# A change to a kernel

A Trainium2 kernel in raw Bass. Each change is traced through the code before it is run; then its result is given, and at the end why.

## The inputs

From the reference program:

~~~python
D_MODEL = 2048
BATCH = 1
SEQ = 256
DEPTH = 1
MIX_WIDTH = D_MODEL
DIFF_WIDTH = MIX_WIDTH // 2
MLA_WIDTH = MIX_WIDTH - DIFF_WIDTH
DIFF_HEAD_DIM = 64
DIFF_V_DIM = 2 * DIFF_HEAD_DIM
DIFF_HEADS = DIFF_WIDTH // DIFF_V_DIM
DIFF_ROT_DIM = DIFF_HEAD_DIM // 4
ROPE_THETA = 500000.0
LAMBDA_INIT_STD = 0.1
MLA_V_DIM = 128
MLA_HEADS = MLA_WIDTH // MLA_V_DIM
MLA_NOPE_DIM = 128
MLA_ROPE_DIM = 64
MLA_ROPE_THETA = 10000.0
Q_LORA_RANK = D_MODEL // 4
KV_LORA_RANK = D_MODEL // 8
D_FF = 4 * D_MODEL
Q_BLOCK = 128
NORM_EPS = 1e-6
N_MOD = 6
DIFF_Q_COLS = DIFF_HEADS * 2 * DIFF_HEAD_DIM
DIFF_K_COLS = DIFF_HEADS * 2 * DIFF_HEAD_DIM
DIFF_V_COLS = DIFF_HEADS * DIFF_V_DIM
IN_COLS = DIFF_Q_COLS + DIFF_K_COLS + DIFF_V_COLS + Q_LORA_RANK + KV_LORA_RANK + MLA_ROPE_DIM
HEAD_DIM = 128
MOBA_HEADS = 8
MOBA_BLOCK = 256
MOBA_TOPK = 3
DSA_HEADS = 8
IDX_HEADS = 16
IDX_DIM = 64
DSA_TOPK_MAX = 256
D_FF_2 = 4 * D_MODEL
ROPE_THETA_2 = 10000.0
Q_CHUNK = 32
RMS_EPS = 1e-6
def setup_inputs(seed=0):
    out = dict(first_inputs(seed))
    for name, value in second_inputs(seed + 1).items():
        if name != "x":
            out[name + "_2"] = value
    return out
def setup_inputs(seed=0):
    import zlib
    import numpy as np
    out = dict(_drawn_inputs(seed))
    spreads = {}
    factors = {'g_norm_mix': 5.476,
     'lambda_q1': 3.966,
     'lambda_k1': 5.527,
     'lambda_q2': 8.0,
     'lambda_k2': 8.0,
     'g_diff_sub': 4.765,
     'g_q_a': 8.0,
     'g_kv_a': 6.742,
     'g_norm_ffn': 2.827,
     'g_pre_mix_2': 2.905,
     'g_post_mix_2': 16.339,
     'g_pre_ffn_2': 49.662,
     'g_post_ffn_2': 89.151}
    for name, (base, spread) in spreads.items():
        noise = np.random.default_rng([zlib.crc32(name.encode()), seed]).standard_normal(out[name].shape)
        drawn = base * np.exp(spread * noise) if base else spread * noise
        out[name] = __import__('jax').numpy.asarray(drawn.astype(out[name].dtype))
    for name, factor in factors.items():
        out[name] = (out[name] * factor).astype(out[name].dtype)
    return out
~~~

## The kernel

This version passes the check below. Parts that the changes do not touch are left out, as marked.

~~~python
from contextlib import ExitStack
import numpy as np
import concourse.bass as bass
from concourse import mybir
ALU = mybir.AluOpType
ACT = mybir.ActivationFunctionType
AX = mybir.AxisListType
F32 = mybir.dt.float32
F32R = mybir.dt.float32r
I32 = mybir.dt.int32
P = 128
D = 2048
S = 256
QT = S // P
KT = D // P
# ... lines 16 to 24 left out
TOPK = S // 4
IDX_SCALE = IDX_DIM ** -0.5 * IDX_HEADS ** -0.5
NEG = -1e30
NEG_INDEX = -3e38
TAKEN = -3.4e38
# ... lines 30 to 33 left out
FULL, HALF = KT // CK, KT // CK // 2
# ... lines 35 to 45 left out
    first, chunk, group = {}, 0, 0
    for name, groups, chunks in phases:
        first[name] = (chunk, group)
        chunk, group = chunk + chunks, group + groups
    first["end"] = (chunk, group)
    return first
def constants():
# ... lines 53 to 72 left out
    causal = np.where(later, np.float32(NEG), np.float32(0))
# ... lines 74 to 97 left out
def build(nc, A, out, at):
# ... lines 99 to 108 left out
    with ctx:
# ... lines 110 to 119 left out
        cross = sb("cross", [P, 4, S])
# ... lines 121 to 128 left out
        tables = sb("tables", [P, 4, S])
        wi = sb("wi", [P, QT, IDX_HEADS])
        top8 = sb("top8", [P, QT, 8])
        work = sb("work", [P, 7, 4 * S])
        with nc.sbuf_tensor("proj", [P, 56, S], F32) as proj:
# ... lines 134 to 136 left out
        ps = ctx.enter_context(nc.psum_tensor("ps", [P, 8, 512], F32))
# ... lines 138 to 163 left out
        MQ, MK, MV, SQ, SK, SV, QI = 0, 8, 16, 24, 32, 40, 48
# ... lines 165 to 177 left out
        ada_used, acc_cleared, seg_reduced, mod_ready = (sem(n) for n in ("ada_used", "acc_cleared", "seg_reduced", "mod_ready"))
# ... lines 179 to 191 left out
        p_turned, pT_ready, pv_done, o_stored = (sem(n) for n in ("p_turned", "pT_ready", "pv_done", "o_stored"))
# ... lines 193 to 202 left out
        KINDS = {"diff": (0, 4), "mla": (4, 2), "moba": (6, 2), "dsa": (8, 2)}
# ... lines 204 to 223 left out
        def _(sp):
# ... lines 225 to 296 left out
            groups(first["v2a"][0], 0, w, 4 * NC, FULL)
            loop("qk2b", w, 6 * NC, 2)
            groups(first["v2b"][0], 0, w, 10 * NC, FULL)
# ... lines 300 to 305 left out
            loop("moba", tiled["w_moba_out_2"], 0, 2, HALF)
            loop("dsa", tiled["w_dsa_out_2"], 0, 2, HALF)
# ... lines 308 to 316 left out
        def _(pool):
            step = [0]
# ... lines 319 to 329 left out
            def link(ins):
                step[0] += 1
                ins.then_inc(pool_step, 1)
                pool.wait_ge(pool_step, step[0])
# ... lines 334 to 341 left out
            for k, inv in enumerate(("inv_m", "inv_d")):
                link(nc.gpsimd.tensor_scalar(ang[0], pos, const(inv), None, ALU.mult))
                for s, lead in enumerate((0.25, 0.0)):
# ... lines 345 to 356 left out
                    pool.wait_ge(pool_step, step[0])
# ... lines 358 to 361 left out
        def _(act):
# ... lines 363 to 369 left out
            def group(n, g, per=FULL, d=0, dg=0, kind="plain", up=0, dup=0, tile=None):
                for c in range(per):
                    split_chunk(n + c + SPLIT, d)
                if kind == "up":
                    act.wait_ge(acts_ready, split0["ffn" if up < 4 * QUARTERS else "preffn"] + 4)
                    act.wait_ge(squared, up + 1 + dup)
                    nc.scalar.activation(f_acts[:, tile, 0:S], cross[:, :, :], ACT.Copy).then_inc(ff_hi, 1)
                if kind == "gate":
                    act.wait_ge(weights_used, n + per + d)
                    act.wait_ge(group_out, g + dg)
                    nc.scalar.activation(cross[:, :, :], out_banks(g), ACT.Exp, scale=-1.0).then_inc(gate_exp, 1)
# ... lines 381 to 404 left out
            def norm_split(name, tile0=0, shift=None):
                tiles, p0 = norm_tiles[name], split0[name]
                for q in range(-(-tiles // 4)):
                    a, b = 4 * q, min(4 * q + 4, tiles)
                    act.wait_ge(normed, p0 + q + 1)
                    if shift is None:
                        nc.scalar.activation(acts[:, tile0 + a:tile0 + b, 0:S], norm_tmp[:, a:b, :], ACT.Copy).then_inc(n_hi, 1)
# ... lines 412 to 430 left out
            nc.scalar.activation(tables[:, :, :], tables[:, :, :], ACT.Sin).then_inc(sin_ready, 1)
# ... lines 432 to 434 left out
            act.wait_ge(mod_ready, 2)
            norm_split("mix", shift=0)
            for phase, groups in (("qk1", 4), ("v1", 2), ("qlat", 1), ("kvlat", 1)):
                n0, g0 = first[phase]
# ... lines 439 to 456 left out
            def attention(kind, q0, v0):
                it0, its = KINDS[kind]
                per = 2 if kind == "diff" else 4
                with act.Fori(it0 + 1, it0 + 1 + its) as step:
                    i = step - (it0 + 1)
                    act.wait_ge(group_out, first["out1" if kind in ("diff", "mla") else "gates"][1])
                    nc.scalar.activation(v_st[:, :, 0:per * P], vtok(v0)[:, :, bass.ds(i * (per * P), per * P)], ACT.Copy)\
                        .then_inc(staged, 1)
                    for t in range(QT):
                        s = ps[:, 2 * t:2 * t + 2, :].rearrange("p b (j n) -> p (b j) n", n=S)
                        if kind in ("moba", "dsa"):
                            s = scores[t]
                        act.wait_ge(neg_max, i * 2 + (2 * it0 + t + 1))
                        for j in range(4):
                            last = nc.scalar.activation(scores[t][:, j, :], s[:, j, :], ACT.Exp, bias=small[:, t, 1, j:j + 1],
                                                        scale=SCALE[kind], accum_out=small[:, t, 2, j:j + 1])
                        last.then_inc(exp_done, 1)
                    for t in range(QT):
                        act.wait_ge(p_turned, i * 2 + (2 * it0 + t + 1))
                        nc.scalar.activation(pT[:, :, 0:per, t * P:(t + 1) * P],
                                             ps[:, 4 + 2 * t:6 + 2 * t, :].rearrange("p k (j n) -> p k j n", n=P)[:, :, 0:per, :],
                                             ACT.Copy).then_inc(pT_ready, 1)
                    act.wait_ge(group_out, first["out1" if kind in ("diff", "mla") else "gates"][1])
                    act.wait_ge(pv_done, step)
                    nc.scalar.activation(proj[:, bass.ds(i * per + q0, per), :],
                                         ps[:, 4:4 + per // 2, :].rearrange("p b (j n) -> p (b j) n", n=S), ACT.Copy).then_inc(o_stored, 1)
            act.wait_ge(mod_ready, 4)
            attention("diff", DQ, DV)
            act.wait_ge(o_stored, 4)
            for h in range(2):
                nc.scalar.activation(work[:, h, :], proj[:, DQ + 4 * h:DQ + 4 * h + 4, :], ACT.Square).then_inc(dn_sq, 1)
            root(head_root, head_mean)
            for h in range(2):
                act.wait_ge(dn_normed, h + 1)
                nc.scalar.activation(acts[:, 4 * h:4 * h + 4, 0:S], work[:, 4 + h, :].rearrange("p (j n) -> p j n", n=S), ACT.Copy).then_inc(dn_hi, 1)
            act.wait_ge(o_split, 1)
            attention("mla", QN, VM)
            def split_o(tile, src, m):
                act.wait_ge(o_stored, m)
# ... lines 496 to 500 left out
            act.wait_ge(mod_ready, 5)
            norm_split("ffn", shift=3)
            def feed_forward(phase, up0, name, src):
                n0, g0 = first[phase]
                def up_groups(n, g, k, dn, dg, dk):
                    with act.Fori(0, 2) as i:
                        for u in range(2):
                            group(n + FULL * u, g + u, FULL, dn + i * (2 * FULL), dg + i * 2, kind="up", up=k + u, dup=dk + i * 2,
                                  tile=bass.ds(i * 8 + 4 * u, 4))
                with act.Fori(0, QUARTERS - 1) as q:
                    up_groups(n0, g0, up0, q * (8 * FULL), q * 8, q * 4)
                    with act.Fori(0, 2) as i:
# ... lines 513 to 516 left out
                squared_groups(phase, name, src, 8 * e + 4)
# ... lines 518 to 523 left out
            act.wait_ge(mod_ready, 9)
            norm_split("premix", shift=6)
            loop("qk2a", 2)
            n0, g0 = first["v2a"]
            for u in range(2):
                group(n0 + FULL * u, g0 + u)
            loop("qk2b", 2)
            for phase, groups in (("v2b", 2), ("qi2", 2), ("ki2", 1)):
                n0, g0 = first[phase]
# ... lines 533 to 546 stand in the diff
            split_o(0, proj[:, MQ:MQ + 8, :], 8)
            split_o(8, proj[:, SQ:SQ + 8, :], 10)
            loop("moba", 2, HALF)
            loop("dsa", 2, HALF)
# ... lines 551 to 559 left out
            act.wait_ge(mod_ready, 11)
# ... lines 561 to 568 left out
        def _(dve):
            links = [0]
            V = nc.vector
            def link(ins):
                links[0] += 1
                ins.then_inc(dve_link, 1)
                dve.wait_ge(dve_link, links[0])
# ... lines 576 to 581 left out
            def start_ada(u, n, d=None):
                acc = ada_acc(n // KT)
                if d is None:
                    col, d = silu[:, n:n + 1], 0
                else:
                    col = silu[:, bass.ds(d * START + n % KT, 1)]
# ... lines 588 to 590 left out
                V.scalar_tensor_tensor(acc, start_ring[u], col, acc, ALU.mult, ALU.add).then_inc(ada_used, ADA)
            def ada(u, n, place, d=0, dcol=None):
                col = n % KT + KT * (n // KT >= N_MOD)
                col = silu[:, bass.ds((d if dcol is None else dcol) + col, 1)]
                part = work[:, bass.ds(place + u, 1), :]
                dve.wait_ge(ada_landed[u], 16 * (n - 2 * KT + 1) + d * 16)
                dve.wait_ge(ada_used, ADA * (n - 1) + u + 1 + d * ADA)
                V.scalar_tensor_tensor(part, ada_ring[u][:, :].unsqueeze(1), col, part, ALU.mult, ALU.add).then_inc(ada_used, 1)
            def clear(k, acc, reduced=0):
                if reduced:
                    dve.wait_ge(seg_reduced, reduced)
                V.memset(ada_acc(acc), 0.0).then_inc(acc_cleared, 1)
                dve.wait_ge(acc_cleared, k + 1)
            def finish(seg):
                dve.wait_ge(seg_reduced, seg + 1)
                b = VEC["b_ada"] + seg * KT
                V.tensor_tensor(mods[:, seg * KT:(seg + 1) * KT], ps[:, 5 + seg % 3, 0:KT], vecs[:, b:b + KT], ALU.add).then_inc(mod_ready, 1)
            def group(n, g, per=FULL, d=0, dg=0, tiles=4, adas=(), out=None, middle=None):
                halves = ADA * len(adas)
                for c in range(per):
                    split_chunk(n + c + SPLIT, d)
                    for h in range(c * halves // per, (c + 1) * halves // per):
                        ada(h % ADA, *adas[h // ADA])
                    if middle is not None and c == MIDDLE:
                        middle()
                dve.wait_ge(weights_used, n + per + d)
                out(out_banks(g, tiles))
            def plain(dst):
                def run(left):
                    V.tensor_copy(dst, left).then_inc(group_out, 1)
                return run
# ... lines 622 to 625 left out
            def residual(tiles, gate):
                def run(left):
                    for j, tile in enumerate(tiles):
                        last = V.scalar_tensor_tensor(xT[:, tile, :], left[:, j, :], mod(gate, tile), xT[:, tile, :], ALU.mult, ALU.add)
                    last.then_inc(group_out, 1)
                return run
            def up(tile, k, dk):
                def run(left):
                    V.tensor_scalar(cross[:, :, :], left, 0.0, None, ALU.max).then_inc(relued, 1)
                    dve.wait_ge(relued, k + 1 + dk)
                    V.tensor_tensor(cross[:, :, :], cross[:, :, :], left, ALU.mult).then_inc(squared, 1)
                    dve.wait_ge(ff_hi, k + 1 + dk)
                    V.tensor_tensor(f_acts[:, tile, S:2 * S], cross[:, :, :], f_acts[:, tile, 0:S].bitcast(F32), ALU.subtract)\
                        .then_inc(group_out, 1)
                return run
            def down(tile):
                def run(left):
                    V.tensor_tensor(y[:, tile, :], y[:, tile, :], left, ALU.add).then_inc(group_out, 1)
                return run
            def gates(tile, k, dk):
                def run(left):
                    dve.wait_ge(gate_exp, k + 1 + dk)
                    V.tensor_scalar(cross[:, :, :], cross[:, :, :], 1.0, None, ALU.add).then_inc(gate_plus, 1)
                    dve.wait_ge(gate_plus, k + 1 + dk)
                    V.reciprocal(proj[:, tile, :], cross[:, :, :]).then_inc(group_out, 1)
                return run
# ... lines 652 to 655 left out
            def add_gated(tile, other, k, dk):
                def run(left):
                    dve.wait_ge(group_out, first["dsa"][1] + k + dk)
                    V.tensor_tensor(cross[:, :, :], proj[:, other, :], left, ALU.mult).then_inc(gated, 1)
                    dve.wait_ge(gated, k + 1 + dk)
                    V.tensor_tensor(proj[:, tile, :], proj[:, tile, :], cross[:, :, :], ALU.add).then_inc(group_out, 1)
                return run
            def loop(phase, pairs, out, per=FULL, n_ada=0, m0=0, place=0):
                n0, g0 = first[phase]
                with dve.Fori(0, pairs) as i:
                    for u in range(2):
                        adas = [(m0 + u * n_ada + k, place, i * (2 * n_ada), i * (2 * n_ada)) for k in range(n_ada)]
# ... lines 668 to 670 left out
            def add_squares(name, q):
                dve.wait_ge(sq_ready, piece0[name] + q + 1)
                if q:
                    dve.wait_ge(sq_added, adds0[name] + q - 1) if adds0[name] + q > 1 else None
                    V.tensor_tensor(sq_sum, sq_sum, sq_piece[q % 2][:, :, :], ALU.add).then_inc(sq_added, 1)
            def total(name, q):
                dve.wait_ge(sq_added, adds0[name] + q - 1)
                dve.wait_ge(sq_ready, piece0[name] + q + 1)
                V.tensor_tensor(sq_sum, sq_sum, sq_piece[q % 2][:, :, :], ALU.add).then_inc(sq_added, 1)
# ... lines 680 to 683 left out
            def inverse_root(total, share, dst, mean, tmp):
                roots[0] += 1
                V.tensor_scalar(mean, total, share, EPS, ALU.mult, ALU.add).then_inc(mean_ready, 1)
# ... lines 687 to 692 left out
            def norm_split(name, src, scale, shift, tile0=0):
                tiles, p0 = norm_tiles[name], split0[name]
                pieces = [(4 * q, min(4 * q + 4, tiles)) for q in range(-(-tiles // 4))]
                def low(q):
# ... lines 697 to 701 left out
                    else:
                        for t in range(a, b):
                            last = V.scalar_tensor_tensor(acts[:, tile0 + t, S:2 * S], norm_tmp[:, t, :], shift(t),
                                                          acts[:, tile0 + t, 0:S].bitcast(F32), ALU.add, ALU.subtract)
# ... lines 706 to 715 left out
            def scale_cols(k, g, seg):
                link(V.scalar_tensor_tensor(cols[:, k, :], mods[:, seg * KT:(seg + 1) * KT], 1.0, vecs[:, VEC[g]:VEC[g] + KT],
                                            ALU.add, ALU.mult))
                return lambda t: cols[:, k, t:t + 1]
            cos_m, sin_m, cos_d, sin_d = (tables[:, k, :] for k in range(4))
            cos128, sin128, cos64, sin64 = (const(n) for n in ("cos128", "sin128", "cos64", "sin64"))
            ropes = [0]
            def rope(x, cos, sin):
# ... lines 724 to 727 left out
                V.tensor_tensor(cross[:, 0:n, :], rot, spread(sin, n), ALU.mult).then_inc(rope_step, 1)
                V.tensor_tensor(x, x, spread(cos, n), ALU.mult).then_inc(rope_step, 1)
                dve.wait_ge(rope_step, 2 * k + 2)
                V.tensor_tensor(x, x, cross[:, 0:n, :], ALU.add).then_inc(roped, 1)
# ... lines 732 to 737 left out
            link(V.tensor_tensor(lam_work[0:1, 0:128].rearrange("p (a n) -> p a n", a=2), lr[:, :, 0, :], lr[:, :, 1, :], ALU.mult))
            V.tensor_reduce(lam_work[0:1, 128:130], lam_work[0:1, 0:128].rearrange("p (a n) -> p a n", a=2), AX.X, ALU.add).then_inc(lam_exp_in, 1)
            dve.wait_ge(silu_exp, 1)
            dve.wait_ge(vecs_ready, 1)
            link(V.tensor_scalar(silu[:, 0:2 * KT], silu[:, 0:2 * KT], 1.0, None, ALU.add))
            link(V.reciprocal(silu[:, 0:2 * KT], silu[:, 0:2 * KT]))
            link(V.tensor_tensor(silu[:, 0:2 * KT], silu[:, 0:2 * KT], vecs[:, VEC["c"]:VEC["c"] + 2 * KT], ALU.mult))
            link(V.tensor_copy(silu[:, 2 * KT:3 * KT], silu[:, KT:2 * KT]))
            dve.wait_ge(lam_exp, 1)
            link(V.tensor_tensor(lam_work[0:1, 132:133], lam_work[0:1, 131:132], lam_work[0:1, 130:131], ALU.subtract))
            V.tensor_scalar(lam_work[0:1, 133:134], lam_work[0:1, 132:133], -LAMBDA_INIT, None, ALU.add).then_inc(lam_row, 1)
# ... lines 749 to 752 left out
            for s in range(2):
                clear(s, s)
            for u in range(START):
                start_ada(u, u)
            for s in range(2):
                with dve.Fori(0, KT // START - (s == 0)) as i:
                    for u in range(START):
                        start_ada(u, KT * s + START * (s == 0) + u, i)
                if s == 0:
# ... lines 762 to 764 left out
                    finish(0)
            clear(2, 0, 1)
            for n in range(SPLIT):
                split_chunk(n)
            finish(1)
            dve.wait_ge(mod_ready, 2)
            norm_split("mix", xT, scale_cols(0, "g_norm_mix", 1), lambda t: mod(0, t))
            clear(3, 1, 2)
            dve.wait_ge(sin_ready, 1)
            for g in range(4):
                group(FULL * g, g, adas=[(2 * KT + 4 * g + k, 0, 0) for k in range(4)], out=plain(proj[:, DQ + 4 * g:DQ + 4 * g + 4, :]),
# ... lines 776 to 778 left out
            for u in range(2):
                group(n0 + FULL * u, g0 + u, adas=[(m + 4 * u + k, 2, 0) for k in range(4)], out=values(vtok(DV)[:, :, u * NC:(u + 1) * NC]),
                      middle=None if u else lambda: rope(proj[:, DK + 4:DK + 8, :], cos_d, sin_d))
            group(*first["qlat"], adas=[(m + 8 + k, 2, 0) for k in range(4)], out=plain(proj[:, QL:QL + 4, :]))
# ... lines 783 to 785 left out
            group(*first["kvlat"], adas=[(m + 12 + k, 2, 0) for k in range(4)], tiles=3, out=kv_latent)
# ... lines 787 to 790 left out
            for s in (2, 3):
                finish(s)
# ... lines 793 to 798 left out
            n0, g0 = first["kvb"]
            rope(proj[:, KPE:KPE + 1, :], cos_m, sin_m)
            for u in range(2):
                if u == 1:
# ... lines 803 to 815 stand in the diff
                        s = ps[:, 2 * t:2 * t + 2, :].rearrange("p b (j n) -> p (b j) n", n=S)
                        dve.wait_ge(scored, it + at_t)
                        if mask is not None:
                            V.tensor_tensor(scores[t], s, spread(mask[t], 4), ALU.add).then_inc(masked, 1)
                            dve.wait_ge(masked, it + (at_t - 2 * KINDS["moba"][0]))
                            s = scores[t]
# ... lines 822 to 827 stand in the diff
                        V.reciprocal(small[:, t, 0, :], small[:, t, 2, :]).then_inc(inv_sum, 1)
                        if kind != "diff":
                            dve.wait_ge(inv_sum, it + (at_t + 2 * KINDS["mla"][0]))
                            for j in range(4):
                                last = V.tensor_scalar(scores[t][:, j, :], scores[t][:, j, :], small[:, t, 0, j:j + 1], None, ALU.mult)
                            last.then_inc(probs_ready, 1)
                        else:
                            dve.wait_ge(inv_sum, i * 4 + (2 * t + 1))
                            V.tensor_scalar(small[:, t, 3, :], small[:, t, 0, :], neg_lam[:, 0:1], None, ALU.mult).then_inc(inv_sum, 1)
                            dve.wait_ge(inv_sum, i * 4 + (2 * t + 2))
                            for j in (2, 3):
                                last = V.tensor_scalar(scores[t][:, j, :], scores[t][:, j, :], small[:, t, 3, j:j + 1], None, ALU.mult)
                            last.then_inc(second_scaled, 1)
                            dve.wait_ge(second_scaled, i * 2 + (t + 1))
                            for j in (0, 1):
# ... lines 843 to 848 stand in the diff
            dve.wait_ge(dn_sum, 1)
            inverse_root(ps[:, 0, 0:HEADS * QT], 1.0 / P, head_root, head_mean, head_tmp)
            for h in range(2):
                n = HEADS * QT // 2
                V.tensor_tensor(work[:, 2 + h, :].rearrange("p (c n) -> p c n", n=P), ident.unsqueeze(1).to_broadcast([P, n, P]),
                                head_root[:, h * n:(h + 1) * n].unsqueeze(2).to_broadcast([P, n, P]), ALU.mult).then_inc(dn_diagonal, 1)
            link(V.tensor_scalar(gain[:, :], vec("g_diff_sub", 0), 1.0 - LAMBDA_INIT, None, ALU.mult))
            for h in range(2):
                dve.wait_ge(dn_spread, h + 1)
                V.scalar_tensor_tensor(work[:, 4 + h, :], proj[:, DQ + 4 * h:DQ + 4 * h + 4, :].rearrange("p j n -> p (j n)"), gain[:, 0:1],
                                       ps[:, 1 + 2 * h:3 + 2 * h, :].rearrange("p b n -> p (b n)"), ALU.mult, ALU.mult).then_inc(dn_normed, 1)
            for h in range(2):
                dve.wait_ge(dn_hi, h + 1)
                last = V.tensor_tensor(acts[:, 4 * h:4 * h + 4, S:2 * S], work[:, 4 + h, :].rearrange("p (j n) -> p j n", n=S),
# ... lines 863 to 865 left out
            attention("mla", QN, QR)
# ... lines 867 to 872 left out
            clear(4, 0)
            n0, g0 = first["out1"]
            for q in range(4):
                group(n0 + FULL * q, g0 + q, adas=[(4 * KT + 4 * q + k, 0, 0) for k in range(4)], out=residual(range(4 * q, 4 * q + 4), 2))
# ... lines 877 to 880 left out
            finish(4)
            dve.wait_ge(mod_ready, 5)
            norm_split("ffn", xT, scale_cols(1, "g_norm_ffn", 4), lambda t: mod(3, t))
            def up_groups(n, g, k, dn=0, dg=0, dk=0, adas=lambda i, u: ()):
                with dve.Fori(0, 2) as i:
                    for u in range(2):
                        group(n + FULL * u, g + u, FULL, dn + i * (2 * FULL), dg + i * 2, adas=adas(i, u),
                              out=up(bass.ds(i * 8 + 4 * u, 4), k + u, dk + i * 2))
            def down_groups(n, g, dn, dg, adas):
                with dve.Fori(0, 2) as i:
                    for u in range(2):
                        group(n + FULL * u, g + u, FULL, dn + i * (2 * FULL), dg + i * 2, adas=adas(i, u), out=down(bass.ds(i * 8 + 4 * u, 4)))
            def squared_groups(phase, name, g1, adas, out):
                n0, g0 = first[phase]
                for q in range(4):
                    group(n0 + FULL * (g1 + q), g0 + g1 + q, adas=adas(q), out=out(q))
# ... lines 897 to 900 left out
            link(V.memset(y[:, :, :], 0.0))
            for s in (5, 6, 7):
                clear(s, s - 5, 5)
            n0, g0 = first["ff1"]
            with dve.Fori(0, QUARTERS - 1) as q:
# ... lines 906 to 909 left out
            finish(5)
            clear(8, 0, 6)
            e = QUARTERS - 1
            up_groups(n0 + 8 * FULL * e, g0 + 8 * e, 4 * e, adas=lambda i, u: [(8 * KT + 2 * u + k, 0, i * 4) for k in range(2)])
            def last_down(q):
                def run(left):
                    tile = slice(4 * q, 4 * q + 4)
                    V.tensor_tensor(y[:, tile, :], y[:, tile, :], left, ALU.add).then_inc(y_summed, 1)
                    dve.wait_ge(y_summed, q + 1)
                    for t in range(4 * q, 4 * q + 4):
                        last = V.scalar_tensor_tensor(xT[:, t, :], y[:, t, :], mod(5, t), xT[:, t, :], ALU.mult, ALU.add)
                    last.then_inc(group_out, 1)
                return run
            dve.wait_ge(mod_ready, 6)
# ... lines 924 to 933 left out
            for s in (6, 7, 8):
                finish(s)
            dve.wait_ge(mod_ready, 9)
            scale = scale_cols(2, "g_pre_mix_2", 7)
# ... lines 938 to 954 stand in the diff
                      middle=(lambda: rope(proj[:, QI:QI + 4, :], cos64, sin64)) if u else None)
            n0, g0 = first["ki2"]
            def index_keys(left):
                V.tensor_copy(tables[:, 3, :], left[:, 0, :])
                V.tensor_scalar(tables[0:IDX_HEADS, 2, :], left[0:IDX_HEADS, 2, :], IDX_SCALE, None, ALU.mult).then_inc(group_out, 1)
            group(n0, g0, tiles=3, out=index_keys, middle=lambda: rope(proj[:, QI + 4:QI + 8, :], cos64, sin64))
            rope(tables[:, 3:4, :], cos64, sin64)
            dve.wait_ge(wi_turned, 1)
            V.tensor_copy(wi[:, :, :], ps[:, 7, 0:QT * IDX_HEADS].rearrange("p (t h) -> p t h", t=QT)).then_inc(wi_copied, 1)
# ... lines 964 to 973 stand in the diff
                t, h0 = b // 4, 4 * (b % 4)
                dve.wait_ge(ix_relu, b + 1)
                for j in range(4):
                    h = h0 + PLACE[j]
                    if b + j > 0:
                        dve.wait_ge(ix_summed, 4 * b + j)
# ... lines 980 to 1008 stand in the diff
            dve.wait_ge(group_out, first["dsa"][1])
            loop("dsa", 2, lambda i, u: add_gated(bass.ds(i * 8 + (GA + 4 * u), 4), bass.ds(i * 8 + (GB + 4 * u), 4), u, i * 2), HALF,
                 1, 10 * KT + 4, 4)
# ... lines 1012 to 1015 left out
            squared_groups("o2", "post", 0, lambda q: [(10 * KT + 8 + 2 * q + k, 4, 0) for k in range(2)],
                           lambda q: plain(y[:, 4 * q:4 * q + 4, :]))
            def post(name, g, seg, k, after=lambda q: None):
                link(V.tensor_tensor(cols[:, k, :], mods[:, seg * KT:(seg + 1) * KT], vecs[:, VEC[g]:VEC[g] + KT], ALU.mult))
                root(name)
                for q in range(4):
                    tile = slice(4 * q, 4 * q + 4)
                    for t in range(4 * q, 4 * q + 4):
                        last = V.scalar_tensor_tensor(y[:, t, :], y[:, t, :], cols[:, k, t:t + 1], rstd, ALU.mult, ALU.mult)
                    link(last)
                    V.tensor_tensor(xT[:, tile, :], xT[:, tile, :], y[:, tile, :], ALU.add).then_inc(x_updated, 1)
# ... lines 1027 to 1034 stand in the diff
            norm_split("preffn", xT, scale, lambda t: mod(9, t))
            dve.wait_ge(acts_ready, split0["preffn"] + 4)
            link(V.memset(y[:, :, :], 0.0))
            clear(11, 0, 11)
            n0, g0 = first["ff2"]
            with dve.Fori(0, QUARTERS - 1) as q:
# ... lines 1041 to 1044 left out
            finish(11)
            dve.wait_ge(mod_ready, 12)
            post("postffn", "g_post_ffn_2", 11, 5)
        @block.tensor
        def _(pe):
# ... lines 1050 to 1057 left out
            def group(n, g, per=FULL, d=0, dg=0, src=acts, tile0=0, width=NC, places=(0, 1, 2, 3), fresh=None, middle=None):
                free(g, dg)
                out = out_banks(g)
                for c in range(per):
                    slot = (n + c) % SPLIT
                    if fresh and CK * c in fresh:
                        pe.wait_ge(*fresh[CK * c])
                    pe.wait_ge(lo_ready, n + c + 1 + d)
                    h = hi[slot][:, 0:CK * width].rearrange("p (t n) -> p t n", n=width)
                    l = lo[slot][:, 0:CK * width].rearrange("p (t n) -> p t n", n=width)
                    for t in range(CK):
                        k = CK * c + t
                        for j, at in enumerate(places):
                            js = slice(j * P, min((j + 1) * P, width))
                            last = product(h[:, t, js], l[:, t, js], src[:, tile0 + k, :], out[0:js.stop - js.start, at, :],
                                           k == 0 and at % 2 == 0, k == CK * per - 1 and (at % 2 == 1 or at + 1 not in places))
                    last.then_inc(weights_used, 1)
                    if middle is not None and c == MIDDLE:
                        middle()
# ... lines 1077 to 1085 left out
            def value_group(n, g, middle=None):
                free(g)
                for c in range(FULL):
# ... lines 1089 to 1096 left out
                    if middle is not None and c == MIDDLE:
                        middle()
            def loop(phase, pairs, per=FULL, tile0=0, fresh=None):
                n0, g0 = first[phase]
                with pe.Fori(0, pairs) as i:
                    for u in range(2):
                        group(n0 + u * per, g0 + u, per, i * (2 * per), i * 2, tile0=tile0, fresh=fresh if u == 0 else None)
# ... lines 1104 to 1114 left out
            def reduce_segment(seg, acc):
                pe.wait_ge(ada_used, ADA * KT * (seg + 1))
                if seg >= 3:
                    pe.wait_ge(mod_ready, seg - 2)
                for t in range(KT):
                    last = M(ps[:, 5 + seg % 3, t:t + 1], ada_acc(acc)[:, t * P:(t + 1) * P], ones[:, 0:1], start=True, stop=True)
                last.then_inc(seg_reduced, 1)
# ... lines 1122 to 1192 left out
            def attention(kind, q0, k0):
                it0, its = KINDS[kind]
                per = 2 if kind == "diff" else 4
                with pe.Fori(0, its) as i:
                    pe.wait_ge(q_staged, i + (it0 + 1))
                    for t in range(QT):
                        for j in range(4):
                            o = ps[:, 2 * t + j % 2, (j // 2) * S:(j // 2 + 1) * S]
                            qs = slice(t * P, (t + 1) * P)
                            if kind == "diff":
                                r = slice(DIFF_DH * (j % 2), DIFF_DH * (j % 2 + 1))
                                last = M(o, q_st[r, j // 2, qs], second_st[r, j // 2, :], start=True, stop=True)
                            elif kind == "mla":
                                r = slice(MLA_ROPE * (j % 2), MLA_ROPE * (j % 2 + 1))
                                M(o, q_st[:, j, qs], proj[:, bass.ds(i * 4 + (k0 + j), 1), :], start=True, stop=False)
                                last = M(o, second_st[r, j // 2, qs], proj[r, KPE, :], start=False, stop=True)
                            else:
                                last = M(o, q_st[:, j, qs], proj[:, bass.ds(i * 4 + (k0 + j), 1), :], start=True, stop=True)
                        last.then_inc(scored, 1)
                    for t in range(QT):
                        pe.wait_ge(probs_ready, i * 2 + (2 * it0 + t + 1))
                        for kt in range(QT):
                            for j in range(per):
                                m = j if kind == "diff" else PLACE[j]
                                last = nc.tensor.transpose(ps[:, 4 + 2 * t + kt, j * P:(j + 1) * P], scores[t][:, m, kt * P:(kt + 1) * P], ident)
                        last.then_inc(p_turned, 1)
                    pe.wait_ge(pT_ready, i * 2 + (2 * it0 + 2))
                    pe.wait_ge(staged, i + (it0 + 1))
                    for j in range(per):
                        for kt in range(QT):
                            last = M(ps[:, 4 + j // 2, (j % 2) * S:(j % 2 + 1) * S], v_st[:, kt, j * P:(j + 1) * P], pT[:, kt, j, :],
                                     start=(kt == 0), stop=(kt == QT - 1))
                    last.then_inc(pv_done, 1)
                    pe.wait_ge(o_stored, i + (it0 + 1))
            attention("diff", DQ, DK)
            for h in range(2):
                pe.wait_ge(dn_sq, h + 1)
                for c in range(HEADS * QT // 2):
                    at = h * HEADS * QT // 2 + c
                    last = M(ps[:, 0, at:at + 1], work[:, h, c * P:(c + 1) * P], ones[:, 0:1], start=True, stop=True)
            last.then_inc(dn_sum, 1)
            for h in range(2):
                pe.wait_ge(dn_diagonal, h + 1)
                for b in range(2):
                    last = M(ps[:, 1 + 2 * h + b, :], ones, work[:, 2 + h, b * 512:(b + 1) * 512], start=True, stop=True)
                last.then_inc(dn_spread, 1)
            attention("mla", QN, KN)
            loop("out1", 2, fresh={0: (o_split, 1), 8: (o_split, 2), 12: (o_split, 3)})
            spread_sum("ffn")
            reduce_segment(4, 0)
            def quarter(n0, g0, dq, fresh=None, last=False):
                with pe.Fori(0, 2) as i:
                    for u in range(2):
                        group(n0 + FULL * u, g0 + u, FULL, dq * (8 * FULL) + i * (2 * FULL), dq * 8 + i * 2, fresh=fresh if u == 0 else None)
                with pe.Fori(0, 2) as i:
# ... lines 1248 to 1250 left out
            def feed_forward(phase, name):
                n0, g0 = first[phase]
                with pe.Fori(0, QUARTERS - 1) as q:
                    quarter(n0, g0, q, normed_pieces(name))
                if phase == "ff1":
                    reduce_segment(5, 0)
# ... lines 1257 to 1260 left out
            for s, acc in ((6, 1), (7, 2), (8, 0)):
                reduce_segment(s, acc)
            spread_sum("premix")
            def rotated_groups(phase, phase_v, q0, fresh=None):
                n0, g0 = first[phase]
                for g in range(4):
                    group(n0 + FULL * g, g0 + g, fresh=fresh if g == 0 else None,
                          middle=g and (lambda: turn("turn128", proj[:, q0 + 4 * g - 4:q0 + 4 * g, :], g0 + g - 1)) or None)
                n1, g1 = first[phase_v]
                for u in range(2):
                    value_group(n1 + FULL * u, g1 + u, None if u else lambda: turn("turn128", proj[:, q0 + 12:q0 + 16, :], g1 - 1))
            rotated_groups("qk2a", "v2a", MQ, normed_pieces("premix"))
            rotated_groups("qk2b", "v2b", SQ)
            n0, g0 = first["qi2"]
            for u in range(2):
                group(n0 + FULL * u, g0 + u, middle=(lambda: turn("turn64", proj[:, QI:QI + 4, :], g0)) if u else None)
# ... lines 1277 to 1289 stand in the diff
                    pe.wait_ge(ix_relu, b - 3)
                for j in range(4):
                    h = h0 + j
                    r = slice(IDX_DIM * (h % 2), IDX_DIM * (h % 2 + 1))
                    last = M(ps[:, 2 * (b % 4) + j % 2, (j // 2) * S:(j // 2 + 1) * S], proj[r, QI + h // 2, t * P:(t + 1) * P], tables[r, 3, :],
# ... lines 1295 to 1300 stand in the diff
            loop("moba", 2, HALF, fresh={0: (o_split, 4), 4: (o_split, 5)})
# ... lines 1302 to 1309 stand in the diff
            reduce_segment(11, 0)
            for q in range(4):
                pe.wait_ge(x_updated, 8 + q + 1)
                for t in range(QT):
# ... lines 1314 to 1320 left out
def kernel(**inputs):
# ... lines 1322 to 1328 left out
    for name, a in given.items():
        arrays[f"in_{name}"] = a
        aps[name] = nc.dram_tensor(f"in_{name}", a.shape, mybir.dt.from_np(a.dtype), kind="ExternalInput").ap()
    out = nc.dram_tensor("out", (1, S, D), F32, kind="ExternalOutput").ap()
# ... lines 1333 to 1335 left out
~~~

## The check

Each version is built for the chip and then run in the instruction-level simulator with its race detector on. The run must end, and the outputs must be finite and agree with the reference within bounds. A version can fail by a data race, a semaphore race, a deadlock, NaN or inf, wrong values, a read of memory that it has not written, or a refusal by the build. The simulator fills memory that was never written with NaN and refuses most reads of bytes that still belong to an earlier tile.

## Change 1, to the kernel above

~~~diff
--- before.py
+++ after.py
@@ -533,14 +533,14 @@
                 for u in range(groups):
                     group(n0 + FULL * u, g0 + u)
             act.wait_ge(group_out, first["gates"][1])
-            act.wait_ge(mod_ready, 9)
-            attention("moba", MQ, MV)
+            act.wait_ge(mod_ready, 10)
             for b in range(8):
                 act.wait_ge(ix_scored, b + 1)
                 if b >= 2:
                     act.wait_ge(ix_summed, 4 * b - 4)
                 nc.scalar.activation([q_st, second_st][b % 2], ps[:, 2 * (b % 4):2 * (b % 4) + 2, :].rearrange("p b (j n) -> p (b j) n", n=S),
                                      ACT.Relu).then_inc(ix_relu, 1)
+            attention("moba", MQ, MV)
             attention("dsa", SQ, SV)
             loop("gates", 4, kind="gate")
             act.wait_ge(weights_used, first["moba"][0])
@@ -803,13 +803,15 @@
                     rope(proj[:, QR:QR + 4, :], cos_m, sin_m)
                 group(n0 + 2 * u, g0 + 2 * u, 2, out=plain(proj[:, KN + 4 * u:KN + 4 * u + 4, :]))
                 values(vtok(VM)[:, :, u * NC:(u + 1) * NC])(out_banks(g0 + 2 * u + 1))
-            def attention(kind, q0, second0=None, mask=None):
+            def attention(kind, q0, second0=None, mask=None, between=None):
                 it0, its = KINDS[kind]
                 per = 2 if kind == "diff" else 4
-                with dve.Fori(0, its) as i:
+                def step(i):
                     if second0 is not None:
                         V.tensor_copy(second_st[:, 0:2, :], proj[:, bass.ds(i * 2 + second0, 2), :])
                     V.tensor_copy(q_st[:, 0:per, :], proj[:, bass.ds(i * per + q0, per), :]).then_inc(q_staged, 1)
+                    if between is not None:
+                        between()
                     it = i * 2
                     for t in range(QT):
                         at_t = 2 * it0 + t + 1
@@ -822,6 +824,8 @@
                         V.tensor_reduce(small[:, t, 0, :], s, AX.X, ALU.max).then_inc(row_max, 1)
                         dve.wait_ge(row_max, it + at_t)
                         V.tensor_scalar(small[:, t, 1, :], small[:, t, 0, :], -SCALE[kind], None, ALU.mult).then_inc(neg_max, 1)
+                    if between is not None:
+                        between()
                     for t in range(QT):
                         at_t = 2 * it0 + t + 1
                         dve.wait_ge(exp_done, it + at_t)
@@ -843,6 +847,12 @@
                                 last = V.scalar_tensor_tensor(scores[t][:, j, :], scores[t][:, j, :], small[:, t, 0, j:j + 1],
                                                               scores[t][:, j + 2, :], ALU.mult, ALU.add)
                             last.then_inc(probs_ready, 1)
+                if between is not None:
+                    for i in range(its):
+                        step(i)
+                else:
+                    with dve.Fori(0, its) as i:
+                        step(i)
             dve.wait_ge(lam_ready, 1)
             dve.wait_ge(group_out, first["out1"][1])
             attention("diff", DQ, DK)
@@ -938,17 +948,19 @@
             root("premix")
             norm_split("premix", xT, scale, lambda t: mod(6, t))
             dve.wait_ge(acts_ready, split0["premix"] + 4)
-            def rotated_groups(phase, phase_v, q0, v0):
+            def rotated_groups(phase, phase_v, q0, v0, m0):
                 n0, g0 = first[phase]
                 for g in range(4):
-                    group(n0 + FULL * g, g0 + g, out=plain(proj[:, q0 + 4 * g:q0 + 4 * g + 4, :]),
+                    group(n0 + FULL * g, g0 + g, out=plain(proj[:, q0 + 4 * g:q0 + 4 * g + 4, :]), adas=[(m0 + g, 0)],
                           middle=g and (lambda: rope(proj[:, q0 + 4 * g - 4:q0 + 4 * g, :], cos128, sin128)) or None)
                 n0, g0 = first[phase_v]
                 for u in range(2):
                     group(n0 + FULL * u, g0 + u, out=values(vtok(v0)[:, :, u * NC:(u + 1) * NC]),
+                          adas=[(m0 + 4 + 2 * u + k, 0) for k in range(2)],
                           middle=None if u else lambda: rope(proj[:, q0 + 12:q0 + 16, :], cos128, sin128))
-            rotated_groups("qk2a", "v2a", MQ, MV)
-            rotated_groups("qk2b", "v2b", SQ, SV)
+            clear(9, 0, 9)
+            rotated_groups("qk2a", "v2a", MQ, MV, 9 * KT)
+            rotated_groups("qk2b", "v2b", SQ, SV, 9 * KT + KT // 2)
             n0, g0 = first["qi2"]
             for u in range(2):
                 group(n0 + FULL * u, g0 + u, out=plain(proj[:, QI + 4 * u:QI + 4 * u + 4, :]),
@@ -964,10 +976,9 @@
             dve.wait_ge(wi_copied, 1)
             dve.wait_ge(group_out, first["gates"][1])
             causal = [const("causal")[:, t * S:(t + 1) * S] for t in range(QT)]
-            dve.wait_ge(mod_ready, 9)
-            attention("moba", MQ, mask=causal)
-            index = [work[:, 5, t * S:(t + 1) * S] for t in range(QT)]
-            dve.wait_ge(o_stored, KINDS["dsa"][0])
+            finish(9)
+            dve.wait_ge(mod_ready, 10)
+            index = [tables[:, t, :] for t in range(QT)]
             for t in range(QT):
                 link(V.tensor_scalar(index[t], causal[t], NEG_INDEX / NEG, None, ALU.mult))
             for b in range(8):
@@ -980,29 +991,28 @@
                     V.scalar_tensor_tensor(index[t], [q_st, second_st][b % 2][:, j, :], wi[:, t, h:h + 1], index[t],
                                            ALU.mult, ALU.add).then_inc(ix_summed, 1)
             dve.wait_ge(ix_summed, 32)
-            for _ in range(TOPK // 8):
-                for t in range(QT):
-                    last = V.max(top8[:, t, :], index[t])
-                link(last)
-                for t in range(QT):
-                    last = V.match_replace(index[t], top8[:, t, :], index[t], TAKEN)
-                link(last)
-            chosen = [cross[:, 2 + t, :] for t in range(QT)]
+            def largest():
+                for _ in range(TOPK // 8 // (2 * KINDS["moba"][1])):
+                    for t in range(QT):
+                        last = V.max(top8[:, t, :], index[t])
+                    link(last)
+                    for t in range(QT):
+                        last = V.match_replace(index[t], top8[:, t, :], index[t], TAKEN)
+                    link(last)
+            attention("moba", MQ, mask=causal, between=largest)
             for t in range(QT):
                 link(V.tensor_scalar(index[t], index[t], TAKEN_BELOW, -NEG, ALU.is_lt, ALU.mult))
-                link(V.scalar_tensor_tensor(tables[:, t, :], index[t], NEG, causal[t], ALU.add, ALU.add))
-            attention("dsa", SQ, mask=[tables[:, t, :] for t in range(QT)])
+                link(V.scalar_tensor_tensor(index[t], index[t], NEG, causal[t], ALU.add, ALU.add))
+            attention("dsa", SQ, mask=index)
             dve.wait_ge(o_stored, 10)
-            clear(9, 0, 9)
-            clear(10, 2, 9)
+            clear(10, 2, 10)
             dve.wait_ge(group_out, first["gates"][1])
             n0, g0 = first["gates"]
             for half, tile0 in enumerate((GA, GB)):
                 with dve.Fori(0, 2) as i:
                     for u in range(2):
                         v = 4 * half + u
-                        group(n0 + v * FULL, g0 + v, FULL, i * (2 * FULL), i * 2, out=gates(bass.ds(i * 8 + (tile0 + 4 * u), 4), v, i * 2),
-                              adas=[(9 * KT + 2 * v + k, 0, i * 4, i * 4) for k in range(2)])
+                        group(n0 + v * FULL, g0 + v, FULL, i * (2 * FULL), i * 2, out=gates(bass.ds(i * 8 + (tile0 + 4 * u), 4), v, i * 2))
             split_o(0, proj[:, MQ:MQ + 8, :], 2)
             split_o(8, proj[:, SQ:SQ + 8, :], 4)
             loop("moba", 2, lambda i, u: times_gate(bass.ds(i * 8 + (GA + 4 * u), 4)), HALF, 1, 10 * KT, 4)
@@ -1027,8 +1037,7 @@
                     after(q)
             post("post", "g_post_mix_2", 8, 3, lambda q: add_squares("preffn", q - 1) if q > 0 else None)
             total("preffn", 3)
-            for s in (9, 10):
-                finish(s)
+            finish(10)
             dve.wait_ge(mod_ready, 11)
             scale = scale_cols(4, "g_pre_ffn_2", 10)
             root("preffn")
@@ -1277,13 +1286,13 @@
             n0, g0 = first["ki2"]
             group(n0, g0, width=P + IDX_HEADS, places=(0, 2), middle=lambda: turn("turn64", proj[:, QI + 4:QI + 8, :], g0 - 1))
             turn("turn64", tables[:, 3:4, :], g0)
+            reduce_segment(9, 0)
             for t in range(QT):
                 last = nc.tensor.transpose(ps[:, 7, t * IDX_HEADS:(t + 1) * IDX_HEADS], tables[0:IDX_HEADS, 2, t * P:(t + 1) * P],
                                            ident[0:IDX_HEADS, 0:IDX_HEADS])
             last.then_inc(wi_turned, 1)
             pe.wait_ge(wi_copied, 1)
-            attention("moba", MQ, MK)
-            pe.wait_ge(o_stored, 8)
+            pe.wait_ge(mod_ready, 10)
             for b in range(8):
                 t, h0 = b // 4, 4 * (b % 4)
                 if b >= 4:
@@ -1295,6 +1304,7 @@
                              start=True, stop=True)
                 last.then_inc(ix_scored, 1)
             pe.wait_ge(ix_relu, 8)
+            attention("moba", MQ, MK)
             attention("dsa", SQ, SK)
             pe.wait_ge(o_stored, 10)
             loop("gates", 4)
@@ -1302,8 +1312,7 @@
             loop("dsa", 2, HALF, 8, fresh={0: (o_split, 6), 4: (o_split, 7)})
             loop("o2", 2, fresh={4 * q: (o_split, 8 + q) for q in range(4)})
             spread_sum("post")
-            for s, acc in ((9, 0), (10, 2)):
-                reduce_segment(s, acc)
+            reduce_segment(10, 2)
             spread_sum("preffn")
             feed_forward("ff2", "preffn")
             spread_sum("postffn")
~~~

### Trace

1. Hunks in order.
 - ACT: `attention("moba")` moves after the eight ReLU blocks, and the mod_ready wait goes from 9 to 10.
 - DVE `attention`: the body becomes `step(i)`, with `between` called twice per step. It is Python-unrolled when `between` is given, else `Fori`.
 - DVE `rotated_groups`: gains adas for segment 9 in acc 0, and `clear(9, 0, 9)` moves ahead of it.
 - DVE: `finish(9)` comes before the index; `index` moves from work[:, 5] to tables[:, 0:2].
 - DVE: top-k is split into `largest()`, run inside moba. The mask is made in place, `clear(10, 2, 10)` is changed, and the gates groups lose their adas.
 - DVE: only `finish(10)` remains later.
 - PE: `reduce_segment(9, 0)` (bank 5) goes before the wi transposes. The index matmuls precede moba behind mod_ready 10, and the o_stored 8 wait is dropped.
 - PE: only `reduce_segment(10, 2)` remains later.

2. ACT counts. ReLU b=0 waits ix_scored 1. b=2 waits ix_summed 4 and overwrites q_st, whose block b=0 sums end at 4. b=7 waits 24 and overwrites second_st, read by b=5, whose sums end at 24. The attention counters (neg_max, exp_done, p_turned, o_stored) depend on `KINDS`, and moba still precedes dsa on every engine, so the series stays monotone. ACT reaches its ReLUs after mod_ready 10, long after mla used q_st.

3. Does an unrolled `step(i)` build the right indices? With i=0, 1, `bass.ds(i * per + q0, per)` gives MQ+0 and MQ+4. `bass.ds` on a plain integer already occurs in `ada` with d=0, and waits take integers elsewhere. For moba t=1, i=1 the wait is scored >= 2 + 2*6+1+1 = 16, which matches PE's eighth iteration (4 diff, 2 mla, 2 moba, two incs each). The masked wait is 2 + (14-12) = 4. `link` uses a Python counter and would break in a `Fori`, but `between` is passed only on the unrolled path. Closed by `if between is not None: for i in range(its)`.

4. Is top-k complete? TOPK = 64, so 64//8 = 8, and 8//(2*2) = 2 rounds per call. There are 2 calls per step and 2 steps: 4*2 = 8 rounds, as before. Each `V.max` pair is linked before `match_replace`, and each replace is linked before the next max. The last accumulation is covered by `dve.wait_ge(ix_summed, 32)`.

5. Are tables[:, 0:2] free and initialised? They held cos_m and sin_m, read on DVE by the mla ropes. The later ropes use cos128/cos64 constants. The weights source is tables[0:16, 2] and the keys are tables[:, 3], both disjoint. The first access in the new role is `V.tensor_scalar(index[t], causal[t], ...)`, a full write that is linked. Moba takes `mask=causal`, so nothing reads the half-made index as a mask.
 In place, the index becomes 1e30 or 0, then adding NEG gives 0 or -1e30, then the causal term is added. That is the old formula, with equal input and output patterns and a link between the two operations. dsa reads it after `link`.

6. Segment 9 coverage. qk2a gives 9KT+0..3. v2a u=0 gives 4, 5; u=1 gives 6, 7. The second call starts at 9KT+8 and ends at 9KT+15, so each n appears once, in ascending order. For n=9KT the ring wait is ada_used >= ADA*(9KT-1)+u+1, met by segment 8. The next n, 10KT, follows directly. The two-element tuples fill n and place, with d=0. The order of ada loads is unchanged, so a loader paced by ada_used fits. The loader itself is left out, though the visible SP weight loops carry no ada argument.

7. Is acc 0 free during the rotated groups? `clear(9, 0, 9)` waits seg_reduced 9, so segment 8 (acc 0) has been read. acc_cleared is at 9 before it and 10 after, matching `k + 1`. ada writes work[:, 0:2]. Norm data cannot be live there: `clear(2, 0, 1)` precedes `norm_split("mix")`, with acc 0 holding data across that norm, so that pattern keeps off these slots. PE reads acc 0 after `ada_used >= ADA*KT*10`. DVE waits seg_reduced 10 in `finish(9)` before attention can write any score buffer.

8. `reduce_segment(9, 0)` and its bank. 5 + 9%3 = bank 5. Its guard mod_ready >= 7 covers segment 6, the former bank-5 user. Could DVE be reading bank 5 from the ki2 group or a turn? PE has just executed `turn("turn64", tables[:, 3:4, :], g0)`, whose source is DVE's evacuation of ki2. The body of `turn` and of `out_banks` is left out, but that source must have been waited for, and it follows the QI+4 rope on DVE. What remains is the one-tile rotated key, 256 columns, in one bank. The passing code shows only that bank 7 was not that bank, because wi goes there beside it. If the turn output starts in bank 5, the reduction would meet DVE's rope read there. The printed lines do not show this, and it stays a small risk.

9. PE's index matmuls. Block b=0 writes banks 0-1, b=2 writes banks 4-5, b=3 banks 6-7. `pe.wait_ge(mod_ready, 10)` comes from DVE's bank-5 read in `finish(9)`, issued after the key rope, the wi copy and the group_out wait. The Trainium skill's PSUM page states that VectorE's queue is strict FIFO. It also warns, on the VectorE page, that a same-engine read-after-write is unsafe without a semaphore; here the consumer is PE after a later DVE operation's completion. The old route also went through a later DVE operation (q_staged), so the relation is the same kind. wi in bank 7 is protected by `wi_copied`, and b=3 follows it.
 b=4 waits ix_relu 1 before reusing banks 0-1; b=7 waits 4. `pe.wait_ge(ix_relu, 8)` clears all banks before moba scores.

10. Removed waits. PE's o_stored 8 is met inside attention: the i=1 moba trip ends on i+(6+1) = 8. DVE's o_stored 8 protected work[:, 5], which is no longer the index. For dsa, DVE rewrites q_st only after exp_done of the last moba trip, hence after its scoring. It rewrites scores only after `scored` from dsa, which PE issues after o_stored 8. For moba, DVE's q_st copy follows ix_summed 32, after the last ReLU write and last sum read. second_st is not written again in moba or dsa.

11. Deadlock check. PE reaches `reduce_segment(9)` needing adas issued in v2b, already behind DVE's ki2 evacuation. DVE `finish(9)` needs that reduction, while PE waits wi_copied, which DVE issues before `finish(9)`. ACT waits mod_ready 10. No cycle. `largest()` needs nothing from other engines.

12. Later accumulators. `clear(10, 2, 10)` runs after o_stored 10, so attention buffers in work are idle; acc_cleared goes 10 to 11. Segment 10 adas use place 4, its slots. `reduce_segment(10, 2)` goes to bank 6 and waits mod_ready 8. `finish(10)` lifts mod_ready to 11, which ACT and DVE await. `clear(11, 0, 11)` follows. Gates need no adas now, since segment 9 is complete.

13. Weighing. Counts, lifetimes and rounds all close. The riskiest access is the early write of bank 5 by `reduce_segment(9, 0)`, ordered after ki2 by the preceding turn and before the index by `pe.wait_ge(mod_ready, 10)`, with only the unseen turn bank open. The forecast is that the version passes.

Verdict before the run: it passes the check (chance of passing: 86 in 100).

### Result

The version passed the check.

## Why change 1 passed

A near version failed with a data race:

~~~text
PsumBankConflict: PSUM bank conflict (core 0): PE WRITE(ps) and the earlier DVE READ(ps) both use PSUM bank 5, partitions 0-31, and nothing orders them: the earlier instruction is DVE instruction #1277 and engine PE is only synchronized with DVE instructions through #1276.
Prior Instruction I-7254 : DVE TensorTensor wait:S[seg_reduced]>=10 out=[dt.float32@mods_set+144:[[192, 128], [1, 16]]] in=[dt.float32@ps_set+2560:[[4096, 128], [1, 16]], dt.float32@vecs_set+295:[[343, 128], [1, 16]]] op=AluOpType.add  update:S[mod_ready]++1
[cut]
~~~

From that version to this one:

~~~diff
--- before.py
+++ after.py
@@ -1293,4 +1293,5 @@
             last.then_inc(wi_turned, 1)
             pe.wait_ge(wi_copied, 1)
+            pe.wait_ge(mod_ready, 10)
             for b in range(8):
                 t, h0 = b // 4, 4 * (b % 4)
~~~

The easiest place to break is PSUM bank 5. Segment 9 is reduced into `ps[:, 5 + seg % 3, t:t + 1]`, which is bank 5 because 9 % 3 = 0, and `finish(9)` reads it on DVE. The change moves the index matmuls directly behind this. Block b=2 writes `2 * (b % 4) + j % 2`, banks 4 and 5. PE's last earlier wait, `pe.wait_ge(wi_copied, 1)`, is met by a DVE instruction issued before `finish(9)`, so it does not cover that read.

`pe.wait_ge(mod_ready, 10)` does: `finish(9)` is the tenth increment of `mod_ready`, carried by the reading instruction itself.

The near version lacks only that line. Its message names the DVE read: it waits `seg_reduced` >= 10, starts at `ps_set+2560` (5 × 512), and increments `mod_ready`. The PE instruction is not named; it is likely block b=2, the first index block to reach bank 5.

Before the change, segment 9 was reduced only after `spread_sum("post")`, so no `finish(9)` read stood near these matmuls.

The deciding rule, from the Trainium skill's PSUM page and the message, is that two engines touching one bank and quadrant need an order.

On a chip. No chip run of this version is shown, and a pass in the simulator leaves that open.

The trace in hindsight. The forecast was right. Step 9 decided it: it ties `pe.wait_ge(mod_ready, 10)` to "DVE's bank-5 read in `finish(9)`" and lists b=2 on banks 4-5. Step 8 supplies the bank, 5 + 9%3 = 5, and the guard value 7. 

Step 8 left open whether the output of `turn` shares bank 5, since its body is left out; the pass settles that for the simulator only. Step 6 leaned on the unseen ada loader and step 7 on an inference from an earlier norm; the run raised nothing against either.

To carry over. When a reduction and its evacuation move next to other matmuls, compute the bank each side uses and check that the writer's wait covers the read: a wait on the semaphore of the read itself or of a later compute instruction of the reading engine, not only on an earlier instruction of that engine.
